# A change to a kernel

A Trainium2 kernel in raw Bass. Each change is traced through the code before it is run; then its result is given, and at the end why.

## The inputs

From the reference program:

~~~python
D_MODEL = 1024
BATCH = 1
SEQ = 512
DEPTH = 1
GRID_W = 64
CTX_LEN = 256
MIX_WIDTH = D_MODEL
HG_WIDTH = MIX_WIDTH // 2
HG_HEADS = 4
HG_KDIM = 128
HG_KEYS = HG_HEADS * HG_KDIM
HG_VDIM = HG_WIDTH // HG_HEADS
SC_WIDTH = MIX_WIDTH - HG_WIDTH
CONV_W = 3
CHUNK = 32
N_EXPERTS = 16
EC_CAPACITY = 2
EXPERT_DFF = 2 * D_MODEL
N_MOD = 6
EPS = 1e-6
IN_COLS = 3 * HG_KEYS + 2 * HG_WIDTH + 3 * SC_WIDTH
PLE_DIM = 256
NSA_HEADS = 8
NSA_GROUPS = 2
NSA_HPG = NSA_HEADS // NSA_GROUPS
HEAD_DIM = 64
CMP_LEN = 32
CMP_STRIDE = 16
CMP_HIDDEN = 256
SEL_LEN = 64
SEL_TOP = 16
WINDOW = 512
Q_BLOCK = 128
FORCE_SCORE = 1e4
CONV_CH = 512
CONV_WIDTH = 31
D_FF = 2816
FFN_CONV_WIDTH = 3
NEG = -1e30
NSA_Q = NSA_HEADS * HEAD_DIM
NSA_KV = 3 * 2 * NSA_GROUPS * HEAD_DIM
NSA_GATE = 3 * NSA_HEADS
CONV_IN = 2 * CONV_CH
MERGE = 2 * D_MODEL
N_IN = NSA_Q + NSA_KV + NSA_GATE + CONV_IN + MERGE
_drawn_inputs = setup_inputs
def setup_inputs(seed=0):
    out = dict(first_inputs(seed))
    for name, value in second_inputs(seed + 1).items():
        if name != "x":
            out[name + "_2"] = value
    return out
def setup_inputs(seed=0):
    import zlib
    import numpy as np
    out = dict(_drawn_inputs(seed))
    spreads = {}
    factors = {'ctx': 7.592,
     'c_ctx': 8.0,
     'norm_mix': 4.583,
     'norm_ffn': 7.118,
     'hg_norm': 8.0,
     'g_mix_2': 2.791,
     'cmp_pos_k_2': 24.063,
     'cmp_pos_v_2': 22.939,
     'conv_b_2': 4.027,
     'conv_ln_g_2': 2.899,
     'conv_ln_b_2': 8.0,
     'b_conv_out_2': 4.956,
     'ffn_conv_b_2': 4.112,
     'g_ple_2': 27.463}
    for name, (base, spread) in spreads.items():
        noise = np.random.default_rng([zlib.crc32(name.encode()), seed]).standard_normal(out[name].shape)
        drawn = base * np.exp(spread * noise) if base else spread * noise
        out[name] = jnp.asarray(drawn.astype(out[name].dtype))
    for name, factor in factors.items():
        out[name] = (out[name] * factor).astype(out[name].dtype)
    return out
~~~

## The kernel

This version passes the check below. Parts that the changes do not touch are left out, as marked.

~~~python
from contextlib import ExitStack
import concourse.bass as bass
from concourse import mybir
F32 = mybir.dt.float32
F32R = mybir.dt.float32r
I32 = mybir.dt.int32
ALU = mybir.AluOpType
ACT = mybir.ActivationFunctionType
AX = mybir.AxisListType
P = 128
T = 512
D = 1024
SLOT = 4096
# ... lines 14 to 27 stand in the diff
)
class Dry:
    def __getattr__(self, name):
        return self
    def __call__(self, *a, **k):
        return self
def build_program(nc, I, out):
    ctx = ExitStack()
    with ctx:
        s = {n: ctx.enter_context(nc.semaphore("s_" + n)) for n in DMA_SEMS + SEMS}
        at, bank_of, count = {}, {}, {}
        def up(ins, name, *key):
            ins.then_inc(s[name], 1)
            count[name] = at[(name, *key)] = at[name] = count.get(name, 0) + 1
        def so_far(name):
            return count.get(name, 0)
        def val(name, *key):
            return at.get((name, *key) if key else name, 1) if counting else at[(name, *key) if key else name]
        NW = 53200
        M = 24832
# ... lines 48 to 57 left out
        def mem(n, at_=None):
            if at_ is None:
# ... lines 60 to 68 left out
        def own(n, at_):
            if (at_, n) not in full:
                full[at_, n] = lay(f"f_{at_}_{n}", at_, n, F32)
            return full[at_, n][:, :]
        def v3(ap, a):
            return ap.rearrange("p (a b) -> p a b", a=a)
# ... lines 75 to 78 left out
        ident = mem(128)
# ... lines 80 to 82 left out
        epst = mem(1)
        blkmask = [mem(128) for _ in range(2)]
        resets = mem(T)
        iota1 = mem(64)
# ... lines 87 to 92 left out
        small = mem(600)
# ... lines 94 to 97 left out
        XT_AT = cursor[0]
        mem(8 * T)
        XT = v3(own(8 * T, XT_AT), 8)
# ... lines 101 to 106 left out
        UH, UL = v3(memR(4096, M + 14336), 8), v3(memR(4096, XT_AT), 8)
        HCH, HCL = v3(memR(2048, M + 18432), 8), v3(memR(2048, M + 12288), 8)
        HF = XT
        CF = v3(own(2048, M + 12288), 8)
        gA, gB, gD, gE = (v3(own(2048, M + 2048 * i), 4) for i in range(4))
# ... lines 112 to 133 left out
        aff = v3(mem(64, M + 15872), 4)
        slotT = v3(mem(64, M + 15936), 4)
        H2 = v3(mem(4096, M), 4)
        xsT = [v3(mem(1024, M + 4096 + 1024 * i), 8) for i in range(2)]
        Sp = [v3(mem(512, M + 6144 + 512 * i), 4) for i in range(2)]
        Sg = v3(mem(512, M + 7168), 4)
        SgT = [mem(512, M + 7680 + 512 * i) for i in range(2)]
        ab = mem(2048, M + 8704)
        hT = v3(mem(2048, M + 10752), 16)
# ... lines 143 to 150 stand in the diff
        sum2, wsum2 = mem(512, M + 25728), mem(512, M + 26240)
        roots = mem(512, M + 26752)[0:64, :]
        eps12, nfw = small[0:64, 594:595], small[:, 528:536]
        ss, dec = small[:, 48:54], small[:, 54:118].rearrange("p (h n) -> p h n", h=4)
        last, ssq, red = small[:, 118:122], small[:, 122:138], small[:, 138:142]
        lb, oml, noml = small[:, 0:8], small[:, 8:16], small[:, 16:24]
        lbm, lb0, lb1 = small[:, 24:32], small[:, 32:40], small[:, 40:48]
        top = small[0:16, 144:208]
        msrc, mT, mperm = small[:, 272:288], small[0:16, 288:416], small[:, 540:556]
# ... lines 160 to 165 stand in the diff
        GT = v3(mem(96, M + 12288), 4)
        kcat = [v3(mem(1024, M + 13440 + 1024 * i), 2) for i in range(2)]
        CO = v3(own(2048, M + 15488), 4)
        CI = v3(mem(2048, M + 17536), 4)
# ... lines 170 to 179 left out
        KC = v3(small[:, 208:272], 2)
        VC = v3(small[:, 400:528], 2)
        st = [small[:, 24 * i:24 * i + 24] for i in range(4)]
        mx, sm = small[:, 96:128], small[:, 144:176]
        rt, nrt = small[:, 572:576], small[:, 536:540]
        YAo = v3(own(4096, M + 8192), 8)
# ... lines 186 to 203 left out
        rfin = small[:, 96:100]
        col, fill_at, rows0, rows1 = {}, [0] * 5, [], []
        def lrows(name, src, n, tile):
# ... lines 207 to 209 left out
            (rows1 if tile else rows0).append((stage[r0:r0 + n, tile, :], src))
# ... lines 211 to 234 left out
        def cols(w, c0, n):
# ... lines 236 to 256 left out
        def oparts(slot):
            dst = v3(slot, 4)
            src = I["w_o_nsa_2"][0].rearrange("(g i d) n -> g d i n", g=2, i=4)
# ... lines 260 to 346 left out
        def sync(sp):
            def load_chunk(c):
                for i, (dst, src) in enumerate(chunks[c][0](whole(c))):
                    sp.dma_start(dst, src).then_inc(s[{ZF: f"zf{i}", CG: f"cg{i}"}.get(c, f"w{pair[c]}")], 16)
# ... lines 351 to 353 left out
            for dst, src in rows0:
                sp.dma_start(dst, src).then_inc(s["rows0"], 16)
            def load_ada(c):
                for dst, src in cols(I["w_ada"][0], 512 * c, 512)(early[c]):
                    sp.dma_start(dst, src).then_inc(s[f"ada{c}"], 16)
# ... lines 359 to 364 left out
            for dst, src in rows1:
                sp.dma_start(dst, src).then_inc(s["rows"], 16)
            for dst, src in (
                (gainrow, I["hg_norm"].to_broadcast([P, 128])),
# ... lines 369 to 371 left out
            ):
                sp.dma_start(dst, src).then_inc(s["small"], 16)
# ... lines 374 to 376 left out
            def ada_pieces(n0, n1):
                for n in range(n0, n1):
                    k, q = divmod(n, 4)
                    i, filled = ada_slot(n)
                    if filled:
# ... lines 382 to 404 left out
            for n in range(NBLK):
                p, r = divmod(n, 24)
                e = 2 * p + r % 2
                if r < 16:
                    k = r % 8 // 2
                    src = I["w_up" if r > 7 else "w_gate"][0, e][256 * k:256 * k + 256, :]
                    src = src.rearrange("(p r) n -> p (r n)", p=P)
                else:
                    k = (r - 16) // 2
                    src = I["w_down"][0, e][512 * k:512 * k + 512, :].rearrange("(p r) n -> p (r n)", p=P)
                if n == 2:
                    sp.wait_ge(s["v_mix"], val("v_mix", "on", 3))
                    sp.wait_ge(s["pe_mix"], val("pe_mix", "xr", 3, 1))
                    sp.dma_start(once_x, src).then_inc(s["mx"], 16)
                    continue
                if n == 7:
# ... lines 421 to 430 stand in the diff
                elif n == 5:
                    sp.wait_ge(s["pe_mix"], val("pe_mix", "res", 7))
                if n < NBLK - 4:
                    sp.dma_start(moe_slot[i], src).then_inc(s[f"m{i}"], 16)
                    continue
                sp.dma_start(moe_slot[i][:, 0:2048], src[:, 0:2048]).then_inc(s[f"m{i}"], 16)
                if r % 2:
# ... lines 438 to 444 stand in the diff
                elif c != CK1 + 1:
                    sp.wait_ge(s[freed(c - 2)[0]], val(*freed(c - 2)))
                if c == GA1:
                    sp.wait_ge(s["pe_val"], val("pe_val", 6))
# ... lines 449 to 457 left out
        def moe_used(n):
            p, r = divmod(n // 2, 12)
            return ("pe_down", p, r - 8) if r >= 8 else ("pe_up", p, r // 4, r % 4)
# ... lines 461 to 476 left out
        def tensor(pe):
            turn = {"order": list(range(8)), "i": 0}
# ... lines 479 to 482 left out
            def take(key, *reader):
                b = turn["order"][turn["i"] % len(turn["order"])]
                turn["i"] += 1
                after(b)
                free[b], bank_of[key] = reader, b
                return banks[b]
# ... lines 489 to 515 left out
            def turn_blocks(o, blocks):
                for n, b in enumerate(blocks):
                    k, m = b.shape[0], b.shape[1]
                    ins = pe.transpose(o[:, m * n:m * n + m] if k == P else o[:, k * n:k * n + k], b, ident[0:k, 0:k])
                return ins
# ... lines 521 to 535 left out
            pe.wait_ge(s["consts"], val("consts", "ident"))
# ... lines 537 to 717 left out
            def wout(c, os_, js, ks, first, last_, *ready_key):
                wh, wl = tiles(c, 8)
                for k in ks:
# ... lines 721 to 723 left out
                    else:
                        pe.wait_ge(s["v_mix"], val("v_mix", "ml", 3))
# ... lines 726 to 729 left out
            def square_sum(g, *reader):
                o = take(("st", g), *reader)
                pe.wait_ge(s["sqs"], val("sqs", g, 7))
# ... lines 733 to 736 left out
            for t in range(4):
                o = take(("mix", t), "v_mix", "ml", t)
                pe.wait_ge(s["v_mix"], val("v_mix", "on", t))
# ... lines 740 to 748 left out
            turn["order"] = list(range(8))
            o = take(("brow",), "v_route", "brow")
            pe.wait_ge(s["small"], 64)
            pe.wait_ge(s["adaT"], val("adaT", "rest"))
            for k in range(8):
                ins = pe.matmul(o[:, 0:16], adaT[:, 24 + k, 0:1].to_broadcast([P, P]), WR[:, k, :], start=k == 0, stop=k == 7)
            up(ins, "pe_route", "brow")
            o = take(("mt",), "v_route", "mT")
            pe.wait_ge(s["v_route"], val("v_route", "msrc"))
            up(pe.transpose(o[0:16, 0:128], msrc, ident), "pe_route", "mt")
            st1 = hold(("st", 1), "v_route", "lg")
            def route_sums(d):
                pe.wait_ge(s["sq"], val("sq", 1, d, 0))
                pe.wait_ge(s["v_route"], val("v_route", "wrm"))
                pe.matmul(st1[0:32, :], WRm[:, d, :], XT[:, d, :], start=d == 0, stop=d == 7)
                up(pe.matmul(st1[32:64, :], onesD[:, 0:32], sq1[d % 2], start=d == 0, stop=d == 7), "pe_sq", 1, d, 0)
            def mod_columns():
                o = take(("mp",), "v_route", "mp")
                pe.wait_ge(s["v_route"], val("v_route", "mT"))
                for h in range(2):
                    for r in range(2):
                        ins = pe.matmul(o[64 * h:64 * h + 64, 16 * r:16 * r + 16], mT[:, r::2], ident[0:16, 0:16],
                                        start=True, stop=True)
                up(ins, "pe_route", "mp")
            for j in range(4):
                o = take(("res", 4 + j), "xt", "res", 4 + j)
# ... lines 775 to 782 left out
            def token_rows(t, half, js=range(4)):
                if js[0] == 0:
                    take(("h2", t, half), "a_route", "h2", t, half)
                o = banks[bank_of["h2", t, half]]
                for j in js:
                    ins = pe.transpose(o[:, 128 * j:128 * j + 128], XT[:, 4 * half + j, 128 * t:128 * t + 128], ident)
                if js[-1] == 3:
                    up(ins, "pe_route", "h2", t, half)
            o = take(("aff",), "v_route", "affl")
            pe.wait_ge(s["v_route"], val("v_route", "lg"))
            for t in range(4):
                ins = pe.transpose(o[:, 64 * t:64 * t + 64], sums[:, 128 * t:128 * t + 128], ident[0:64, 0:64])
            up(ins, "pe_route", "aff")
# ... lines 796 to 799 left out
            for t in range(4):
                ins = pe.transpose(o[0:16, 128 * t:128 * t + 128], aff[:, t, :], ident)
            up(ins, "pe_route", "affT")
            for r in range(2, 8):
                t, half = divmod(r, 2)
                for step, js in (("max", (0, 1)), ("rep", (2, 3))):
                    pe.wait_ge(s["v_route"], val("v_route", step, r))
                    token_rows(t, half, js)
            for name, src in (("hit", wk[0]), ("place", wk[1])):
                o = take((name,), "v_route", "slotT")
                pe.wait_ge(s["v_route"], val("v_route", name))
                for t in range(4):
                    ins = pe.transpose(o[:, 16 * t:16 * t + 16], src[:, 128 * t:128 * t + 128], ident[0:16, 0:16])
                up(ins, "pe_route", name)
            def gather(p, k):
                i = p % 2
                o = take(("xs", p, k), "v_gather", "xs", p, k)[:, 0:128]
# ... lines 817 to 823 stand in the diff
                o = take(("sgT", p), "v_gather", "sgT", p)
                pe.wait_ge(s["v_gather"], val("v_gather", "sg", p))
                up(turn_blocks(o, [Sg[:, t, :] for t in range(4)]), "pe_gather", "sgT", p)
            def combine(p, d):
                o = take(("cb", p, d), "xt", "moe", p, d)
                pe.wait_ge(s["ys"], val("ys", p, 1))
                pe.wait_ge(s["v_gather"], val("v_gather", "sgT", p))
                up(pe.matmul(o[:, :], ys[:, 128 * d:128 * d + 128], SgT[p % 2], start=True, stop=True), "pe_comb", p, d)
            def landed_block(n):
                if n == 2:
                    pe.wait_ge(s["mx"], 16)
                    return lambda c: once_x[:, c:c + 512]
# ... lines 836 to 843 stand in the diff
                    for fc in range(4):
                        reader = ("v_up", p, fc) if kind else ("a_up", p, fc)
                        claim(4 * kind + fc, ("up", p, kind, fc), *reader)
                ws = [landed_block(24 * p + 8 * kind + 2 * k + e) for e in range(2)]
                for r in range(2):
                    pe.wait_ge(s["v_gather"], val("v_gather", "xs", p, 2 * k + r))
# ... lines 850 to 855 left out
                        for f_, *arg in between:
                            f_(*arg)
                up(ins, "pe_up", p, kind, k)
            def turn_h(p, fc):
# ... lines 860 to 865 stand in the diff
            for p in range(8):
                turn["order"], turn["i"] = [6, 7, 4, 5] if p else [4, 5, 6, 7], 0
                for k in range(4):
                    if p:
# ... lines 870 to 877 left out
                turn["order"], turn["i"] = [0, 1, 2, 3], 0
                for k in range(4):
                    if p < 7 and 0 < k < 3:
                        expert_up(p, 1, k, (gather, p + 1, 2 * k - 2))
# ... lines 882 to 887 stand in the diff
                if p < 7:
                    for k in range(4, 8):
                        gather(p + 1, k)
                for fc in range(1, 4):
                    turn_h(p, fc)
                o = [claim(4 + f, ("y", p, f), "ys", p, f) for f in range(2)]
                for k in range(4):
                    ws = [landed_block(24 * p + 16 + 2 * k + e) for e in range(2)]
                    pe.wait_ge(s["hT"], val("hT", p, k))
                    for r in range(4):
                        for f in range(2):
                            for e in range(2):
                                if p == 7 and f == 0 and (k, r) in ((2, 2), (3, 2), (3, 3)):
                                    pe.wait_ge(s[f"{'mg' if k == 2 else 'mh' if r == 2 else 'mq'}{e}"], 16)
                                ins = pe.matmul(o[f][64 * e:64 * e + 64, :], hT[:, 4 * k + r, 64 * e:64 * e + 64],
                                                ws[e](1024 * r + 512 * f), start=k + r == 0, stop=k == 3 and r == 3)
                    up(ins, "pe_down", p, k)
            st2 = claim(6, ("st", 2), "a_fin1", "root")
            turn["order"], turn["i"] = [7, 0, 1], 0
            def two_sums():
                pe.wait_ge(s["sqs"], val("sqs", 2, 7))
# ... lines 909 to 942 left out
            for j in range(4):
                if j == 1:
                    for name, row in (("rr", 0), ("r1", 32)):
                        o = take((name,), "a_fin1", name)
                        pe.wait_ge(s["v_fin1"], val("v_fin1", "rr"))
                        up(pe.matmul(o[:, :], ident[row:row + 32, row:row + 1].to_broadcast([32, P]), roots[row:row + 32, :],
                                     start=True, stop=True), "pe_z", name)
                    o = claim(6, ("rt",), "v_fin1", "rt")
                    for t in range(4):
                        ins = pe.transpose(o[:, 64 * t:64 * t + 64], roots[:, 128 * t:128 * t + 128], ident[0:64, 0:64])
# ... lines 953 to 956 left out
            def columns(c, c0, m, i):
# ... lines 958 to 1209 left out
        def scalar(a):
            def bank(*key):
                return banks[bank_of[key]] if key in bank_of else banks[0]
            def copy(o, i):
                return a.activation(o, i, ACT.Copy)
# ... lines 1215 to 1221 left out
            def square(g, d, ready_key, which=0, gain=1.0):
                bufs = (sq1, sq2, sq3, sq4, sq4)[g - 1]
                k = len(done[g])
                a.wait_ge(s["xt"], val("xt", *ready_key))
# ... lines 1226 to 1247 left out
            for t in range(4):
# ... lines 1249 to 1252 left out
                a.wait_ge(s["pe_pre"], val("pe_pre", "xt", t, 0))
# ... lines 1254 to 1265 left out
            a.wait_ge(s["pe_pre"], val("pe_pre", "xt", 3, 1))
# ... lines 1267 to 1277 left out
            def ctx_gate(d):
                for h2 in range(2):
                    a.wait_ge(s["pe_proj"], val("pe_proj", "cgate", d, h2))
# ... lines 1281 to 1320 left out
            for t in range(2):
                for half in range(2):
                    a.wait_ge(s["pe_proj"], val("pe_proj", "cf", t, half))
# ... lines 1324 to 1327 left out
            for t in range(4):
                a.wait_ge(s["pe_proj"], val("pe_proj", "vtok", t))
                up(copy(vtok[:, t, :], bank("vtok", t)[:, :]), "a_proj", "vtok", t)
# ... lines 1331 to 1333 left out
            for t in range(2):
                a.wait_ge(s["pe_proj"], val("pe_proj", "vctx", t))
                up(copy(vctx[:, t, :], bank("vctx", t)[:, :]), "a_proj", "vctx", t)
# ... lines 1337 to 1343 left out
            for h in range(4):
                a.wait_ge(s["pe_proj"], val("pe_proj", "q", h))
                up(copy(qT[:, h, :], bank("q", h)[:, :]), "a_proj", "q", h)
# ... lines 1347 to 1355 left out
            for j in range(4):
                a.wait_ge(s["pe_fill"], val("pe_fill", "c", j))
                up(copy(u[:, j, :], bank("cv", "c", j)[:, :]), "a_fill", "c", j)
# ... lines 1359 to 1362 left out
            for j in range(2):
                a.wait_ge(s["v_fill"], val("v_fill", "u", j))
                up(a.activation(ymix[:, j, :], u[:, j, :], ACT.Copy, scale=col["conv_w"][:, 4 + j:5 + j]), "a_fill", "y0", j)
            tokens(1)
            for j in range(2, 4):
                a.wait_ge(s["v_fill"], val("v_fill", "u", j))
                up(a.activation(ymix[:, j, :], u[:, j, :], ACT.Copy, scale=col["conv_w"][:, 4 + j:5 + j]), "a_fill", "y0", j)
            for j in range(4):
# ... lines 1371 to 1373 left out
                up(copy(YH[j], ymix[:, j, :]), "a_fill", "yh", j)
# ... lines 1375 to 1377 left out
            for t in range(4):
                if t % 2 == 0:
                    up(copy(osb[:, t, :], banks[t][:, :]), "a_mix", "osb", t)
                    a.wait_ge(s["a_mix"], val("a_mix", "osb", t))
                else:
                    a.wait_ge(s["v_mix"], val("v_mix", "osb", t))
                up(a.activation(osq[:, t, :], osb[:, t, :], ACT.Square), "a_mix", "osq", t)
            a.wait_ge(s["v_mix"], val("v_mix", "ssq", 3))
            up(a.activation(ssq, ssq, ACT.Sqrt, bias=epst, scale=1.0 / 128), "a_mix", "ssq")
            for t in range(4):
                z = slice(128 * t, 128 * t + 128)
                a.wait_ge(s["pe_mix"], val("pe_mix", "o", t))
                up(copy(MH[:, :, z], v3(bank("mix", t)[:, :], 4)), "a_mix", "mh", t)
            for t in range(4):
                for half in range(2):
                    a.wait_ge(s["pe_mix"], val("pe_mix", "xr", t, half))
                    up(copy(XT[:, 4 * half:4 * half + 4, 128 * t:128 * t + 128], v3(bank("xr", t, half)[:, :], 4)),
                       "a_mix", "xr", t, half)
            a_divide(a, WO + 1)
            for d in range(8):
# ... lines 1398 to 1413 stand in the diff
                    a.wait_ge(s["v_up"], val("v_up", p - 1, 3))
                for fc in range(4):
# ... lines 1416 to 1421 stand in the diff
                a.wait_ge(s["pe_down"], val("pe_down", p, 3))
                if p:
                    a.wait_ge(s["pe_comb"], val("pe_comb", p - 1, 7))
                for f in range(2):
                    up(copy(ys[:, 512 * f:512 * f + 512], bank("y", p, f)[:, :]), "ys", p, f)
            a.activation(small[:, 592:593], epst, ACT.Sqrt)
            a_divide(a, CG, [0])
            for d in range(8):
                a.wait_ge(s["xt"], val("xt", "moe", 7, d))
                a.wait_ge(s["v_fin1"], val("v_fin1", "gain"))
                up(a.activation(U2H[:, d, :], XT[:, d, :], ACT.Copy, scale=gain12[:, d:d + 1]), "u2h", 1, d)
# ... lines 1433 to 1437 left out
            up(a.activation(roots, bank("st", 2)[0:64, :], ACT.Sqrt, bias=eps12), "a_fin1", "root")
            def normed(gen, d):
                a.wait_ge(s["v_norm"], val("v_norm", gen, d))
                up(copy(U2H[:, d, :], FTS[gen][d % 2]), "u2h", gen, d)
            for name, o in (("rr", rr), ("r1", r1)):
                a.wait_ge(s["pe_z"], val("pe_z", name))
                up(copy(o, bank(name)[:, :]), "a_fin1", name)
# ... lines 1445 to 1448 left out
            for w_ in range(2):
                a.wait_ge(s["v_z"], val("v_z", "kcr", w_))
                for g in range(2):
                    for l2 in range(2):
                        ins = copy(kcat[w_][64 * l2:64 * l2 + 64, g, 0:512 - l2], ct[w_][64 * g:64 * g + 64, l2:512])
                up(ins, "a_z", "kcat", w_)
            def plain(i, m):
# ... lines 1456 to 1458 left out
                up(copy(ct[i][0:m, :], bank("ct", i)[0:m, :]), "a_z", "ct", i)
# ... lines 1460 to 1464 left out
            def queries(i):
                a.wait_ge(s["pe_z"], val("pe_z", "q2", i))
                up(a.activation(q2[:, i, :], bank("q2", i)[:, :], ACT.Copy, scale=0.125), "a_z", "q2", i)
            def exps(un, g):
                Pb, nm, su = scored_at(un), st[un % 4][:, 0:8], st[un % 4][:, 8:16]
                a.wait_ge(s["v_att"], val("v_att", "nm", un))
                for t in range(4):
                    o = Pb[:, 1280 * g + off[t]:1280 * g + off[t] + 128 * (t + 1)]
                    j = 4 * g + t
                    up(a.activation(o, o, ACT.Exp, bias=nm[:, j:j + 1], scale=rt[:, t:t + 1], accum_out=su[:, j:j + 1]),
                       "a_att", "s", un, g, t)
            def turned(un, g):
                for n, kt, m in ((0, 0, 4), (2, 2, 3)):
# ... lines 1478 to 1481 left out
                    up(copy(o, bank("pT", un, g, n)[:, 0:128 * m]), "turned_a", un, g, n)
            def high_output(i):
# ... lines 1484 to 1486 left out
                up(copy(OH[:, i, :], banks[i % 2][:, :]), "oh", i)
# ... lines 1488 to 1535 left out
            for d in range(8):
# ... lines 1537 to 1544 left out
                if d == 4:
# ... lines 1546 to 1550 left out
                    for j in range(4):
                        a.wait_ge(s["v_mrg"], val("v_mrg", "xn", j))
                        up(a.activation(CO[:, j, :], CO[:, j, :], ACT.Silu, scale=col["ln_g"][:, j:j + 1],
                                        bias=col["ln_b"][:, j:j + 1]), "a_mrg", "co", j)
# ... lines 1555 to 1562 left out
            def gained(gen, d, gain, name):
                a.wait_ge(s["xt"], val("xt", name, d))
# ... lines 1565 to 1572 left out
            def centre_tap(part, o, t, n):
# ... lines 1574 to 1576 left out
                up(a.activation(o, scaled_up[part], ACT.Identity, scale=col["fcw2"][:, n:n + 1],
                                bias=col["fcb"][:, n:n + 1]), "a_ffn", part, t)
# ... lines 1579 to 1642 left out
        def vector(v):
            def bank(*key):
                return banks[bank_of[key]] if key in bank_of else banks[0]
            def own_wait(name):
                v.wait_ge(s[name], max(1, so_far(name)))
# ... lines 1648 to 1658 left out
            def add_squares(g, d):
                v.wait_ge(s["sq"], val("sq", g, d, 0))
# ... lines 1661 to 1663 left out
                else:
                    own_wait("sqs")
# ... lines 1666 to 1673 left out
            for t in range(4):
# ... lines 1675 to 1677 left out
                v.wait_ge(s["pe_pre"], val("pe_pre", "xt", t, 1))
                up(v.tensor_copy(XT[:, 4:8, 128 * t:128 * t + 128], v3(bank("xt", t, 1)[:, :], 4)), "v_pre", "xt", t, 1)
# ... lines 1680 to 1694 left out
            v.wait_ge(s["a_pre"], val("a_pre", "xt", 3, 0))
# ... lines 1696 to 1754 left out
            def ada_sums(n0, n1):
                for n in range(n0, n1):
                    k, q = divmod(n, 4)
                    i, filled = ada_slot(n)
                    o = acc[:, 1024 * q:1024 * q + 1024]
                    v.wait_ge(s[f"g{i}"], 16 * filled + 16)
# ... lines 1761 to 1809 left out
            v.wait_ge(s["small"], 64)
# ... lines 1811 to 1875 left out
            up(v.tensor_tensor(adaT[:, 16:48, :], bank("adaR")[:, 0:64].rearrange("p (t r) -> p t r", r=2),
                               col["b_ada"][:, 16:48].unsqueeze(2).to_broadcast([P, 32, 2]), ALU.add), "adaT", "rest")
# ... lines 1878 to 1883 left out
            for t in range(4):
                if t % 2:
                    up(v.tensor_copy(osb[:, t, :], banks[t][:, :]), "v_mix", "osb", t)
                v.wait_ge(s["a_mix"], val("a_mix", "osq", t))
                up(v.tensor_reduce(ssq[:, 4 * t:4 * t + 4], v3(osq[:, t, :], 4), AX.X, ALU.add), "v_mix", "ssq", t)
            v.wait_ge(s["a_mix"], val("a_mix", "ssq"))
            up(v.reciprocal(ssq, ssq), "v_mix", "rs")
            own_wait("v_mix")
            for t in range(4):
                o4 = v3(osb[:, t, :], 4)
                up(v.tensor_tensor(o4, o4, ssq[:, 4 * t:4 * t + 4].unsqueeze(2).to_broadcast([P, 4, 128]), ALU.mult),
                   "v_mix", "os", t)
                own_wait("v_mix")
                up(v.tensor_tensor(osb[:, t, :], osb[:, t, :], gtok[:, t, :], ALU.mult), "v_mix", "on", t)
            for t in range(4):
                z = slice(128 * t, 128 * t + 128)
                v.wait_ge(s["a_mix"], val("a_mix", "mh", t))
                up(v.tensor_tensor(ML[:, :, z], v3(bank("mix", t)[:, :], 4), MH[:, :, z].bitcast(F32), ALU.subtract),
                   "v_mix", "ml", t)
            v_divide(v, WO + 1)
            v.wait_ge(s["a_mix"], val("a_mix", "xr", 3, 1))
            v.wait_ge(s["adaT"], val("adaT", "rest"))
            v.memset(flat(WRm), 0.0)
            up(v.tensor_copy(msrc[:, 8:16], adaT[:, 24:32, 0]), "v_route", "shift")
# ... lines 1908 to 1910 left out
            up(v.tensor_tensor(WRm[:, :, 0:16], WR, msrc[:, 0:8].unsqueeze(2).to_broadcast([P, 8, 16]), ALU.mult),
               "v_route", "wrm")
            for d in range(8):
                if d == 4:
                    v.wait_ge(s["pe_route"], val("pe_route", "brow"))
                    up(v.tensor_copy(brow, bank("brow")[:, 0:16]), "v_route", "brow")
                    v.wait_ge(s["pe_route"], val("pe_route", "mt"))
                    up(v.tensor_copy(mT, bank("mt")[0:16, 0:128]), "v_route", "mT")
                if d == 5:
                    v.wait_ge(s["pe_route"], val("pe_route", "mp"))
# ... lines 1921 to 1926 left out
                up(v.scalar_tensor_tensor(out=XT[:, d, :], in0=bank("res", d)[:, :], scalar=adaT[:, 16 + d, 0:1],
                                          in1=XT[:, d, :], op0=ALU.mult, op1=ALU.add), "xt", "res", d)
            v.wait_ge(s["pe_sq"], val("pe_sq", 1, 7, 0))
            up(v.tensor_copy(sums, bank("st", 1)[0:64, :]), "v_route", "lg")
# ... lines 1931 to 1937 stand in the diff
            own_wait("v_route")
            up(v.tensor_tensor(aff, aff, brow.unsqueeze(1).to_broadcast([P, 4, 16]), ALU.add), "v_route", "affb")
            rb = red.unsqueeze(2).to_broadcast([P, 4, 16])
            own_wait("v_route")
            up(v.tensor_reduce(red, aff, AX.X, ALU.max), "v_route", "mx")
            own_wait("v_route")
            up(v.tensor_tensor(aff, aff, rb, ALU.subtract), "v_route", "affs")
            v.wait_ge(s["a_route"], val("a_route", "affe"))
            up(v.tensor_reduce(red, aff, AX.X, ALU.add), "v_route", "sm")
            own_wait("v_route")
            up(v.reciprocal(red, red), "v_route", "rs")
            own_wait("v_route")
            up(v.tensor_tensor(aff, aff, rb, ALU.mult), "v_route", "affn")
            v.wait_ge(s["pe_route"], val("pe_route", "affT"))
# ... lines 1952 to 1959 left out
            up(v.tensor_scalar(wk[0], wk[0], 0.0, None, ALU.is_lt), "v_route", "hit")
            own_wait("v_route")
            up(v.tensor_tensor_scan(wk[1], ones256[0:16, 0:1].to_broadcast([16, T]), wk[0], 0.0, ALU.mult, ALU.add), "v_route", "place")
            v.wait_ge(s["pe_route"], val("pe_route", "hit"))
            up(v.tensor_copy(flat(slotT), bank("hit")[:, 0:64]), "v_route", "hitT")
            own_wait("v_route")
            v.wait_ge(s["pe_route"], val("pe_route", "place"))
# ... lines 1967 to 1981 stand in the diff
                v.wait_ge(s["v_gather"], val("v_gather", "sp", p))
                if p:
                    v.wait_ge(s["pe_gather"], val("pe_gather", "sgT", p - 1))
                up(v.tensor_tensor(g4, s4, af, ALU.mult), "v_gather", "sg", p)
            def gather(p, ks):
                if p > 1:
                    v.wait_ge(s["pe_up"], val("pe_up", p - 2, 1, 3))
                for k in ks:
                    v.wait_ge(s["pe_gather"], val("pe_gather", "xs", p, k))
                    up(v.tensor_scalar(xsT[p % 2][:, k, :], bank("xs", p, k)[:, 0:128],
                                       mperm[:, k:k + 1], mperm[:, 8 + k:9 + k], ALU.mult, ALU.add), "v_gather", "xs", p, k)
            def gates(p):
                v.wait_ge(s["pe_gather"], val("pe_gather", "sgT", p))
                if p > 1:
                    v.wait_ge(s["pe_comb"], val("pe_comb", p - 2, 7))
                up(v.tensor_copy(SgT[p % 2], bank("sgT", p)[:, :]), "v_gather", "sgT", p)
# ... lines 1998 to 2007 stand in the diff
            up(v.tensor_tensor(nfw, col["norm_final"], col["norm_final"], ALU.mult), "v_fin1", "nf2")
            own_wait("v_fin1")
            up(v.tensor_scalar(nfw, nfw, EPS, 1.0 / D, ALU.add, ALU.mult), "v_fin1", "nfw")
            for p in range(8):
# ... lines 2012 to 2021 left out
                for fc in range(4):
                    v.wait_ge(s["a_up"], val("a_up", p, fc))
                    o = ab[:, 512 * fc:512 * fc + 512].rearrange("a (k p) -> a p k", k=4)
                    up(v.tensor_tensor(o, bank("up", p, 1, fc).rearrange("a (p k) -> a p k", k=4),
                                       stm[:, fc, :].rearrange("a (p k) -> a p k", k=4), ALU.mult), "v_up", p, fc)
                if p < 7:
                    gather(p + 1, range(4, 8))
            for d in range(8):
# ... lines 2030 to 2033 left out
                v.wait_ge(s["xt"], val("xt", "moe", 7, d))
                up(v.scalar_tensor_tensor(out=U2L[:, d, :], in0=XT[:, d, :], scalar=gain12[:, d:d + 1],
                                          in1=U2H[:, d, :].bitcast(F32), op0=ALU.mult, op1=ALU.subtract), "u2l_v", 1, d)
                v.wait_ge(s["sq"], val("sq", 2, d, 0))
                if d == 0:
                    ins = v.tensor_scalar(wsum2, sq2[0], nfw[:, 0:1], None, ALU.mult)
                else:
                    own_wait("wsq")
                    ins = v.scalar_tensor_tensor(out=wsum2, in0=sq2[d % 2], scalar=nfw[:, d:d + 1], in1=wsum2,
                                                 op0=ALU.mult, op1=ALU.add)
                up(ins, "wsq", d)
# ... lines 2045 to 2048 left out
            def normed(gen, d, gain, r_):
# ... lines 2050 to 2052 left out
                up(v.scalar_tensor_tensor(out=f, in0=XT[:, d, :], scalar=gain[:, d:d + 1], in1=r_, op0=ALU.mult, op1=ALU.mult),
# ... lines 2054 to 2057 left out
            v.memset(small[:, 208:272], 0.0)
# ... lines 2059 to 2062 left out
            v.wait_ge(s["a_fin1"], val("a_fin1", "root"))
            up(v.reciprocal(roots, roots), "v_fin1", "rr")
# ... lines 2065 to 2130 left out
            def scored(un, n):
# ... lines 2132 to 2135 left out
                for g in range(2):
                    for t in ([0, 1], [2], [3])[n]:
                        N, c0, j = 128 * (t + 1), 128 * (t == 1), 4 * g + t
# ... lines 2139 to 2374 left out
            def token_scale(d):
                v.wait_ge(s["pe_ple"], val("pe_ple", "pg", max(3, d)))
                if d > 1:
                    v.wait_ge(s["xt"], val("xt", "pg", d - 2))
# ... lines 2379 to 2393 left out
                up(v.tensor_tensor(XT[:, d, :], XT[:, d, :], fg[d % 2], ALU.add), "xt", "pg", d)
# ... lines 2395 to 2398 left out
            v.wait_ge(s["xt"], val("xt", "pg", 7))
            up(v.tensor_scalar(E[:, 7, :], XT[:, 7, :], col["g_final"][:, 7:8], None, ALU.mult), "v_ple", "yt", 7)
            v.wait_ge(s["a_fin"], val("a_fin", "root"))
# ... lines 2402 to 2493 left out
~~~

## The check

Each version is built for the chip and then run in the instruction-level simulator with its race detector on. The run must end, and the outputs must be finite and agree with the reference within bounds. A version can fail by a data race, a semaphore race, a deadlock, NaN or inf, wrong values, a read of memory that it has not written, or a refusal by the build. The simulator fills memory that was never written with NaN and refuses most reads of bytes that still belong to an earlier tile. The race detector takes semaphore waits and drains, with what follows from them, as order. Queue order serves between TensorE's matmuls and transposes, except in the row-tile case below; on another engine it does not order a compute instruction's write after an earlier compute instruction's read, whatever the distance. It also counts as data races, when nothing orders them, two engines on one PSUM bank and 32-partition quadrant, reads included; two matmuls from different row tiles of one tiling mode into one bank and quadrant; and two Pool instructions in which different Q7 cores both read or both write the same 16 partitions, the cores being counted from each operand's start partition. A wait on an engine's compute instruction covers its earlier compute instructions. Most reads of SBUF or PSUM bytes last written under another tensor's name are refused, padding included.

## Change 1, to the kernel above

~~~diff
--- before.py
+++ after.py
@@ -14,14 +14,14 @@
 EPS = 1e-6
 NEG = -1e30
 DMA_SEMS = (*(f"g{i}" for i in range(6)), *(f"cg{i}" for i in range(4)), *(f"zf{i}" for i in range(4)), "x0", "x1", "rows0", "rows", "small", "ctx", "ada0", "ada1", "ada2", "ada3", "w0", "w1", "ptok", "out",
-            *(f"m{i}" for i in range(7)), "mx", "my", "mg0", "mg1", "mh0", "mh1", "mq0", "mq1")
+            *(f"m{i}" for i in range(7)), "mx", "my", "mw", "mg0", "mg1", "mh0", "mh1", "mq0", "mq1")
 SEMS = (
     "hi", "lo_v", "pe_gla",
     "pe_pre", "pe_ada", "pe_proj", "pe_scores", "pe_scan", "pe_inter", "pe_fill", "pe_mix", "pe_route", "pe_gather",
     "pe_up", "pe_down", "pe_comb", "pe_sq", "pe_z", "pe_cmp", "pe_att", "pe_val", "pe_mrg", "pe_ffn", "pe_ple", "pe_fin",
     "consts", "stage0", "cp0", "acc", "a_pre", "v_pre", "adatmp", "adaT", "uh", "hx", "ul_v",
     "a_proj", "v_proj", "a_gla", "v_gla", "state", "a_fill", "v_fill", "g_y",
-    "a_mix", "v_mix", "xt", "sq", "sqs", "wsq", "a_route", "v_route", "v_gather", "a_up", "v_up", "hT", "ys",
+    "a_mix", "v_mix", "xt", "sq", "sqs", "wsq", "a_route", "v_route", "pe_again", "xt_again", "v_gather", "a_up", "v_up", "hT", "ys",
     "a_fin1", "v_fin1", "v_norm", "u2h", "u2l_v", "a_z", "v_z", "taps", "a_cmp", "v_cmp", "a_att", "v_att", "g_att",
     "turned_a", "turned_v", "oh", "ol", "a_mrg", "v_mrg", "a_ffn", "v_ffn", "gh", "gl_v",
     "a_ple", "v_ple", "a_fin", "v_fin",
@@ -143,8 +143,18 @@
         NBLK, NSLOT = 192, 7
         moe_slot = [own(4096, a_) for a_ in (M + 20176, M + 24272, 0, 4096, M + 16080, 8192, 12288)]
         once_x, once_y, once_z = own(4096, M + 8704), own(3072, M + 12800), own(1024, M + 5120)
-        NTH = {n: i for i, n in enumerate(n for n in range(NBLK) if n not in (2, 7))}
-        RING = {i: n for n, i in NTH.items()}
+        once_w = own(4096, XT_AT)
+        slot_order = list(range(NSLOT))
+        SLOT_OF, FILLED, BEFORE, held = {}, {}, {}, {}
+        for m, n in enumerate(n for n in range(NBLK) if n not in (2, 7, 9)):
+            if m == 18:
+                slot_order[4], slot_order[5] = slot_order[5], slot_order[4]
+            if m == 24:
+                slot_order[3], slot_order[4] = slot_order[4], slot_order[3]
+            i = SLOT_OF[n] = slot_order[m % NSLOT]
+            BEFORE[n] = held.get(i)
+            FILLED[n] = FILLED.get(held.get(i), 0) + 1
+            held[i] = n
         ys = mem(1024, M + 12800)
         stm = v3(mem(2048, M + 13824), 4)
         sq2 = [mem(512, M + 24704), mem(512, M + 25216)]
@@ -160,6 +170,7 @@
         U2H, U2L = v3(memR(4096, M), 8), v3(memR(4096, M + 4096), 8)
         r1, rr = mem(512, M + 12416), mem(512, M + 19584)
         gain12, rtok, brow = small[:, 560:568], small[:, 568:572], small[:, 576:592]
+        roott = small[:, 595:599]
         q2 = v3(mem(2048, M + 8192), 4)
         KR = v3(mem(1024, M + 10240), 2)
         VS = mem(1024, M + 11264).rearrange("p (b t n) -> p b t n", b=2, t=4)
@@ -421,10 +432,13 @@
                     sp.dma_start(once_y, src[:, 0:3072]).then_inc(s["my"], 16)
                     sp.dma_start(once_z, src[:, 3072:4096]).then_inc(s["my"], 16)
                     continue
-                m = NTH[n]
-                i = m % NSLOT
-                if m >= NSLOT:
-                    used = moe_used(RING[m - NSLOT])
+                if n == 9:
+                    sp.wait_ge(s["pe_route"], val("pe_route", "h2", 3, 1))
+                    sp.dma_start(once_w, src).then_inc(s["mw"], 16)
+                    continue
+                i = SLOT_OF[n]
+                if BEFORE[n] is not None:
+                    used = moe_used(BEFORE[n])
                     sp.wait_ge(s[used[0]], val(*used))
                 elif n == 3:
                     sp.wait_ge(s["pe_mix"], val("pe_mix", "res", 3))
@@ -438,7 +452,7 @@
                     for name, c0, c1 in (("mg", 2048, 4096),) if k == 2 else (("mh", 2048, 3072), ("mq", 3072, 4096)):
                         for e_ in range(2):
                             src = I["w_down"][0, 14 + e_][512 * k:512 * k + 512, :].rearrange("(p r) n -> p (r n)", p=P)
-                            sp.dma_start(moe_slot[NTH[n - 1 + e_] % NSLOT][:, c0:c1], src[:, c0:c1]).then_inc(s[f"{name}{e_}"], 16)
+                            sp.dma_start(moe_slot[SLOT_OF[n - 1 + e_]][:, c0:c1], src[:, c0:c1]).then_inc(s[f"{name}{e_}"], 16)
             for c in range(N1, NC_):
                 if c < N1 + 2:
                     sp.wait_ge(s["pe_down"], val("pe_down", 7, 1 + c - N1))
@@ -817,7 +831,8 @@
                 pe.wait_ge(s["v_gather"], val("v_gather", "sp", p))
                 for t in range(4):
                     pe.wait_ge(s["a_route"], val("a_route", "h2", t, k // 4))
-                    ins = pe.matmul(o, H2[:, t, 128 * k:128 * k + 128], Sp[i][:, t, :], start=t == 0, stop=t == 3)
+                    ins = pe.matmul(o, H2[:, t, 256 * (k // 2) + k % 2:256 * (k // 2) + 256:2], Sp[i][:, t, :],
+                                    start=t == 0, stop=t == 3)
                 up(ins, "pe_gather", "xs", p, k)
             def gates(p):
                 i = p % 2
@@ -836,8 +851,11 @@
                 if n == 7:
                     pe.wait_ge(s["my"], 32)
                     return lambda c: once_y[:, c:c + 512] if c < 3072 else once_z[:, c - 3072:c - 2560]
-                i, filled = NTH[n] % NSLOT, NTH[n] // NSLOT
-                pe.wait_ge(s[f"m{i}"], 16 * (filled + 1))
+                if n == 9:
+                    pe.wait_ge(s["mw"], 16)
+                    return lambda c: once_w[:, c:c + 512]
+                i = SLOT_OF[n]
+                pe.wait_ge(s[f"m{i}"], 16 * FILLED[n])
                 return lambda c: moe_slot[i][:, c:c + 512]
             def expert_up(p, kind, k, *between):
                 if k == 0:
@@ -860,6 +878,9 @@
                 o = take(("hT", p, fc), "hT", p, fc)
                 pe.wait_ge(s["v_up"], val("v_up", p, fc))
                 up(turn_blocks(o, [ab[:, 512 * fc + 128 * j:512 * fc + 128 * j + 128] for j in range(4)]), "pe_up", "h", p, fc)
+            def turn_again(j):
+                o = take(("again", j), "xt_again", j)
+                up(turn_blocks(o, [H2[:, t, 128 * j:128 * j + 128] for t in range(4)]), "pe_again", j)
             turn["order"], turn["i"] = [6, 7, 4, 5], 0
             gather(0, 0)
             gather(0, 1)
@@ -882,6 +903,9 @@
                         gather(p + 1, 2 * k - 1)
                     else:
                         expert_up(p, 1, k)
+                if p == 0:
+                    for j in range(8):
+                        turn_again(j)
                 if p < 7:
                     gates(p + 1)
                 turn_h(p, 0)
@@ -1398,16 +1422,14 @@
                 square(1, d, ("res", d))
             a.activation(small[:, 592:593], epst, ACT.Sqrt)
             a.wait_ge(s["pe_route"], val("pe_route", "aff"))
-            up(a.activation(rtok, v3(bank("aff")[:, 0:256], 4)[:, :, 32], ACT.Sqrt, bias=epst), "a_route", "root")
+            up(a.activation(roott, v3(bank("aff")[:, 0:256], 4)[:, :, 32], ACT.Sqrt, bias=epst), "a_route", "root")
             a.activation(small[:, 593:594], epst, ACT.Exp)
             a.wait_ge(s["v_route"], val("v_route", "affs"))
             up(a.activation(flat(aff), flat(aff), ACT.Exp), "a_route", "affe")
             for t in range(4):
                 for half in range(2):
                     a.wait_ge(s["pe_route"], val("pe_route", "h2", t, half))
-                    o = H2[:, t, 512 * half:512 * half + 512].rearrange("p (k r c) -> p k r c", k=2, r=2)
-                    up(a.activation(o, bank("h2", t, half).rearrange("p (k c r) -> p k r c", k=2, r=2), ACT.Copy,
-                                    scale=rtok[:, t:t + 1]), "a_route", "h2", t, half)
+                    up(copy(H2[:, t, 512 * half:512 * half + 512], bank("h2", t, half)[:, :]), "a_route", "h2", t, half)
             for p in range(8):
                 a.wait_ge(s["pe_up"], val("pe_up", p, 0, 3))
                 if p:
@@ -1416,6 +1438,10 @@
                     up(a.activation(stm[:, fc, :], bank("up", p, 0, fc)[:, :], ACT.Silu), "a_up", p, fc)
                 if p:
                     a.wait_ge(s["pe_down"], val("pe_down", p - 1, 3))
+                if p == 0:
+                    for j in range(8):
+                        a.wait_ge(s["pe_again"], val("pe_again", j))
+                        up(copy(XT[:, j, :], bank("again", j)[:, :]), "xt_again", j)
                 for fc in range(4):
                     a.wait_ge(s["pe_up"], val("pe_up", "h", p, fc))
                     up(copy(flat(hT[:, 4 * fc:4 * fc + 4, :]), bank("hT", p, fc)[:, :]), "hT", p, fc)
@@ -1931,7 +1957,7 @@
             v.wait_ge(s["pe_route"], val("pe_route", "aff"))
             turned = v3(bank("aff")[:, 0:256], 4)
             v.wait_ge(s["a_route"], val("a_route", "root"))
-            up(v.reciprocal(rtok, rtok), "v_route", "rtok")
+            up(v.reciprocal(rtok, roott), "v_route", "rtok")
             own_wait("v_route")
             up(v.tensor_tensor(aff, turned[:, :, 0:16], rtok.unsqueeze(2).to_broadcast([P, 4, 16]), ALU.mult),
                "v_route", "affl")
@@ -1967,15 +1993,15 @@
             up(v.tensor_tensor(flat(slotT), flat(slotT), bank("place")[:, 0:64], ALU.mult), "v_route", "slotT")
             def gather_masks(p):
                 i = p % 2
-                s4 = Sp[i].rearrange("p t (e s) -> p t e s", e=2)
-                io = iota1.unsqueeze(1).unsqueeze(1).to_broadcast([P, 4, 2, 64])
-                sl = slotT[:, :, 2 * p:2 * p + 2].unsqueeze(3).to_broadcast([P, 4, 2, 64])
-                af = aff[:, :, 2 * p:2 * p + 2].unsqueeze(3).to_broadcast([P, 4, 2, 64])
                 if p > 1:
                     v.wait_ge(s["pe_gather"], val("pe_gather", "sgT", p - 2))
                 else:
                     v.wait_ge(s["v_route"], val("v_route", "slotT"))
-                up(v.tensor_tensor(s4, io, sl, ALU.is_equal), "v_gather", "sp", p)
+                for t in range(4):
+                    for e in range(2):
+                        ins = v.tensor_scalar(Sp[i][:, t, 64 * e:64 * e + 64], iota1, slotT[:, t, 2 * p + e:2 * p + e + 1],
+                                              rtok[:, t:t + 1], ALU.is_equal, ALU.mult)
+                up(ins, "v_gather", "sp", p)
             def gate_mask(p):
                 s4, g4 = (z.rearrange("p t (e s) -> p t e s", e=2) for z in (Sp[p % 2], Sg))
                 af = aff[:, :, 2 * p:2 * p + 2].unsqueeze(3).to_broadcast([P, 4, 2, 64])
@@ -1998,10 +2024,14 @@
             def combine(p, ds):
                 for d in ds:
                     v.wait_ge(s["pe_comb"], val("pe_comb", p, d))
+                    if p == 0:
+                        v.wait_ge(s["xt_again"], val("xt_again", d))
                     up(v.scalar_tensor_tensor(out=XT[:, d, :], in0=bank("cb", p, d)[:, :], scalar=adaT[:, 40 + d, 0:1],
                                               in1=XT[:, d, :], op0=ALU.mult, op1=ALU.add), "xt", "moe", p, d)
             gather_masks(0)
             gather(0, range(8))
+            up(v.tensor_tensor(aff, aff, roott.unsqueeze(2).to_broadcast([P, 4, 16]), ALU.mult), "v_route", "affr")
+            own_wait("v_route")
             gate_mask(0)
             gates(0)
             up(v.tensor_tensor(gain12, col["norm_final"], col["g_mix"], ALU.mult), "v_fin1", "gain")
~~~

### Trace

1. The hunks, in order.
 - Semaphores `mw`, `pe_again` and `xt_again` are added.
 - The ring excludes block 9, adds `once_w = own(4096, XT_AT)`, and gets two slot swaps.
 - `roott = small[:, 595:599]` is added.
 - SP loads block 9 after `h2 3,1`, and waits on `BEFORE[n]`.
 - The tail halves use `SLOT_OF`.
 - PE gather reads H2 with step 2.
 - `landed_block` uses `mw` and `FILLED`.
 - `turn_again` is defined, then called at p=0.
 - ACT writes `roott`, copies H2 plainly, and copies the `again` banks into XT.
 - DVE takes the reciprocal from `roott`, builds `Sp` with scalars, waits on `xt_again`, and multiplies `aff` by `roott`.

2. Name of `once_w`. `XT = v3(own(8 * T, XT_AT), 8)` has 8*512 = 4096, so `own` finds the key (XT_AT, 4096) already in `full`. Block 9 and XT share one tensor, and no read crosses names.

3. Does block 9's DMA overwrite XT while it is still read? SP waits for `pe_route h2 3 1`, the last token transpose (r=7, js (2,3)). PE's earlier `route_sums` reads are covered by that. ACT's squares read XT too, but `route_sums(d)` waits `sq 1,d,0`, and each square waits `xt res d`. The DVE updates are therefore ordered as well. No access of XT before the load is left unordered.

4. Block 9 is p=0, r=9: kind 1, k=0, e=1. `expert_up(0,1,0)` asks for blocks 8 and 9. Block 9 waits `mw` 16, one DMA of 16. ACT rewrites XT after `pe_again j`, which PE issues after all kind 1 matmuls and after its own `mw` wait. Both the DMA write and PE's reads are behind that wait.

5. Are the restored values right? H2 is now a plain copy: row = token, column 512*half + 128*j + channel. For j=5, H2 columns 640..767 are channels of XT[:,5,:]. `turn_blocks` puts the block for t at bank columns 128t, which matches XT's token order. XT therefore returns unscaled. PE waited for every `a_route h2 t, k//4` in `gather(0, k)` for k=0..7, so H2 is complete. H2 spans M..M+4096; `xsT` starts at M+4096, so nothing has overwritten it.

6. Gather indices. The old layout put channel 256(k//2)+2c+(k%2) at column 128k+c. The new slice for k=0 is 0:256:2, for k=3 is 257:512:2, and for k=7 is 769:1024:2. Each has 128 elements and the same channels. It is a free-dimension step, so partitions are unaffected, and the half k//4 waited for is the right one.

7. Scaling. Old: H2*rtok gathered by a 0/1 mask. New: mask*rtok against raw H2, the same product. `Sg` is Sp*aff, which would carry an extra rtok, but `aff` is multiplied by `roott`, whose reciprocal is rtok, and this cancels. It is done after `gather(0, range(8))` and before `gate_mask(0)`, with `own_wait`. PE's reads of `aff` ended at `affT`, on which DVE waited. ACT's root write is behind `a_route root`.

8. New operands. `tensor_scalar` takes two [P,1] fp32 pointer scalars; the Trainium skill's Vector page asks that two such scalars share a dtype, and they do. Outputs cover t 0..3, e 0..1, 64 columns each, all 512 columns. The increment on the eighth covers the earlier seven. For p>1, `pe_gather sgT p-2` follows both PE gathers and, through `sg p-2`, DVE's own read of `Sp`. `rtok` sits at 568..571, clear of `gain12` and `rt` columns. `roott` 595..598 is past `eps12` at 594 and inside 600.

9. Do the slots and counts hold? First trips: n=0,1,3,4,5,6,8 take slots 0..6 as before. n=10 is m=7, slot 0, waiting `moe_used(0)` = pe_up 0,0,0. From n=10, m=n-3. At m=18 the order becomes 0,1,2,3,5,4,6: n=21 to slot 5 (held by m=12), n=22 to slot 4 (m=11). At m=24 it becomes 0,1,2,5,3,4,6: n=27 to slot 5 after m=18 (n=21, pe_down 0,2), n=28 to slot 3 after m=17. `FILLED` counts per slot from the previous holder, so n=27 has 4 in slot 5 (6, 15, 21, 27). The waited pair 20,21 is issued long before 27, so no cycle forms.

10. Last trips: n=188..191 are m=185..188, slots 5,3,4,6; n=186, 187 have slots 1 and 2. The tail parts write `SLOT_OF[n - 1 + e_]` with mg/mh/mq, matching the reads. The following chunk N1 waits pe_down 7,1 and N1+1 waits 7,2. Where `whole(c)` lies is left out. If N1 lands at offset 0 (slot 2, block 187) and N1+1 at 8192 (slot 5, block 188), both are free at those waits. The old map freed offsets 0 and 4096 at 7,1 and 8192 at 7,2, and still held 12288, which agrees with 4096-wide chunks at 0 and 8192. The exact destination remains unseen. Slot 1 overlaps `sq2` at M+24704, but squares of group 2 follow `xt moe 7`, behind pe_down 7,3.

11. Can `turn_again` deadlock? Banks 0..3 rotate; their earlier readers are `a_up 0,fc` and `v_gather xs 1,k`. ACT finishes `a_up` before its first `pe_again` wait. The fifth take waits `xt_again 0`, which ACT gives before it turns to `hT`. DVE's v_up waits only a_up and the kind 1 banks in the printed lines. Eight takes modulo four leave the rotation unchanged. The DVE lines at the head of the loop are left out; the `xs 1,k` takes that they serve for k = 0..3 precede `turn_again` on PE.

12. Readers of XT afterwards: `combine(0, d)` waits `xt_again d` before reading and writing XT; later rounds follow on the `xt` chain. SP's wait at n=9 holds back only blocks 10 onward, none needed before `h2 3,1`.

13. Weighing: no fault follows from the printed lines. The riskiest new access is block 9's DMA over XT, closed in front by `pe_route h2 3 1` and behind by `pe_again` and `xt_again`. The residual risk is the hidden placement of the tail chunks against the rotated slots. The forecast is a pass.

Verdict before the run: it passes the check (chance of passing: 85 in 100).

### Result

The version passed the check. It also gave the right result on a Trainium2 chip.

## Why change 1 passed

A near version was refused by the build:

~~~text
AssertionError: matmul: the stationary operand (lhsT) lowers to [[28368, 128], [1, 64], [128, 2]], which must be a [K, M] pattern with exactly one free dimension (got 3 dims including the partition dim); slice or rearrange lhsT so its free dims merge (the compiler back end: "RHS AP can only have one free dimension")
  line 2524, in kernel: build_program(nc, aps, out)
  line 2506, in build_program: block.tensor(tensor)
  line 910, in tensor: turn_again(j)
  line 884, in turn_again: ins = pe.transpose(o[:, 128 * t:128 * t + 128], b[:, 64 * (j % 2):64 * (j % 2) + 64, :], ident)
~~~

From that version to this one:

~~~diff
--- before.py
+++ after.py
@@ -832,5 +832,6 @@
                 for t in range(4):
                     pe.wait_ge(s["a_route"], val("a_route", "h2", t, k // 4))
-                    ins = pe.matmul(o, H2[:, t, 128 * k:128 * k + 128], Sp[i][:, t, :], start=t == 0, stop=t == 3)
+                    ins = pe.matmul(o, H2[:, t, 256 * (k // 2) + k % 2:256 * (k // 2) + 256:2], Sp[i][:, t, :],
+                                    start=t == 0, stop=t == 3)
                 up(ins, "pe_gather", "xs", p, k)
             def gates(p):
@@ -880,8 +881,5 @@
             def turn_again(j):
                 o = take(("again", j), "xt_again", j)
-                for t in range(4):
-                    b = H2[:, t, 256 * (j // 2):256 * (j // 2) + 256].rearrange("p (r c) -> p c r", r=2)
-                    ins = pe.transpose(o[:, 128 * t:128 * t + 128], b[:, 64 * (j % 2):64 * (j % 2) + 64, :], ident)
-                up(ins, "pe_again", j)
+                up(turn_blocks(o, [H2[:, t, 128 * j:128 * j + 128] for t in range(4)]), "pe_again", j)
             turn["order"], turn["i"] = [6, 7, 4, 5], 0
             gather(0, 0)
@@ -1432,6 +1430,5 @@
                 for half in range(2):
                     a.wait_ge(s["pe_route"], val("pe_route", "h2", t, half))
-                    o = H2[:, t, 512 * half:512 * half + 512].rearrange("p (k r c) -> p k r c", k=2, r=2)
-                    up(copy(o, bank("h2", t, half).rearrange("p (k c r) -> p k r c", k=2, r=2)), "a_route", "h2", t, half)
+                    up(copy(H2[:, t, 512 * half:512 * half + 512], bank("h2", t, half)[:, :]), "a_route", "h2", t, half)
             for p in range(8):
                 a.wait_ge(s["pe_up"], val("pe_up", p, 0, 3))
~~~

The easiest place to break was the H2 layout. XT is lent to block 9, so `turn_again` must rebuild it from H2 by transposes, and the gather must still pick channels in pairs (r). Both take H2 as the stationary operand. The rule, from the message, is that lhsT has exactly one free dimension. The near version stored H2 de-interleaved and had to re-interleave in the transpose: `b[:, 64 * (j % 2):64 * (j % 2) + 64, :]` lowers to `[1, 64], [128, 2]`. These cannot merge, since the outer step of 1 is not the 256 that two inner steps of 128 span, and the build refused.

Here H2 is a plain copy. `H2[:, t, 128 * j:128 * j + 128]` has one free run of 128. The gather carries the interleave as `256 * (k // 2) + k % 2:256 * (k // 2) + 256:2`, one free dimension of step 2 and count 128, naming the same channels as the old slice.

Order also holds. Block 9's load waits for `val("pe_route", "h2", 3, 1)`. ACT rewrites XT only after `pe_again`, behind the matmuls that read `once_w`. `combine(0, ...)` waits for `xt_again`. Removing any of these waits was not run. The version passed in the simulator and gave the right result on the chip.

The trace in hindsight. The forecast was right. Steps 5 and 6 decided it: the plain H2 copy restores XT, and slices such as 257:512:2 keep the gather's channels. One sentence of step 8 is false: PE issues `gates(p + 1)` before `gather(p + 1, k)` for k = 4..7, so from p = 3 on `pe_gather sgT p-2` does not cover those four gathers' reads of `Sp`. Printed waits that do cover them include DVE's own on `pe_gather xs` in its `gather`; where the later `gather_masks` calls stand after them is left out. The conclusions of the other steps hold. Recounted: n=27 is the fourth fill of slot 5 (6, 15, 21, 27), and the last four blocks sit in slots 5, 3, 4, 6. A gap remains: step 6 checks the slice's contents but never the single free dimension required of lhsT, the rule that refused the near version. Step 10 guessed where the tail chunks land, and step 11 rested partly on left-out DVE lines. The pass settles both doubts for the simulator's check, and the chip gave the right result.

To carry over. When a change moves a re-layout between an engine copy and a matmul or transpose, lower each stationary slice to steps and counts: a stepped slice is one free dimension, while a rearranged pair whose steps do not merge is refused.
